# A change to a kernel

A Trainium2 kernel in Tile for eight cores. Each change is traced through the code before it is run; then its result is given, and at the end why.

## The inputs

From the reference program:

~~~python
D_MODEL = 1024
BATCH = 1
SEQ = 256
DEPTH = 2
D_MIX = D_MODEL
GROUP_W = D_MIX // 4
MLA_HEADS = 4
MLA_NOPE = 64
MLA_ROPE = 32
MLA_V = GROUP_W // MLA_HEADS
MLA_Q_LORA = 192
MLA_KV_LORA = 128
ML_HEADS = 4
ML_DH = GROUP_W // ML_HEADS
ML_CHUNK = 64
SC_CH = GROUP_W
SC_WIDTH = 3
DF_HEADS = 4
DF_V = GROUP_W // DF_HEADS
DF_DK = DF_V // 2
Q_BLOCK = 128
ROPE_THETA = 10000.0
N_EXPERTS = 16
N_GROUPS = 4
E_PER_GROUP = N_EXPERTS // N_GROUPS
TOPK_GROUPS = 1
TOP_K = 2
D_EXPERT = 256
DN_ALPHA = (2 * DEPTH) ** 0.25
DN_BETA = (8 * DEPTH) ** -0.25
LN_EPS = 1e-5
RMS_EPS = 1e-6
IN_SIZES = (
    MLA_Q_LORA, MLA_KV_LORA, MLA_ROPE,
    GROUP_W, GROUP_W, GROUP_W, ML_HEADS, ML_HEADS, GROUP_W,
    SC_CH, SC_CH, SC_CH,
    2 * DF_HEADS * DF_DK, 2 * DF_HEADS * DF_DK, DF_HEADS * DF_V,
)
IN_COLS = sum(IN_SIZES)
kernel_name = "hybrid_mla_mlstm_conv_diffattn_grouped_moe"
_drawn_inputs = setup_float32
def setup_float32(seed: int = 0) -> dict:
    key = jax.random.key(0)
    ks = iter(jax.random.split(key, 32))
    f32 = jnp.float32
    L = DEPTH
    def nrm(shape, scale):
        return jax.random.normal(next(ks), shape, f32) * scale
    def gain(shape):
        return 1.0 + nrm(shape, 0.02)
    return {
        "x": nrm((BATCH, SEQ, D_MODEL), 1.0),
        "c": nrm((BATCH, D_MODEL), 1.0),
        "w_ada": nrm((L, D_MODEL, 6 * D_MODEL), 0.5 * D_MODEL ** -0.5),
        "b_ada": nrm((L, 6 * D_MODEL), 0.02),
        "w_in": nrm((L, D_MODEL, IN_COLS), D_MODEL ** -0.5),
        "mla_g_q": gain((L, MLA_Q_LORA)),
        "mla_g_kv": gain((L, MLA_KV_LORA)),
        "mla_w_uq": nrm((L, MLA_Q_LORA, MLA_HEADS * (MLA_NOPE + MLA_ROPE)), MLA_Q_LORA ** -0.5),
        "mla_w_ukv": nrm((L, MLA_KV_LORA, MLA_HEADS * (MLA_NOPE + MLA_V)), MLA_KV_LORA ** -0.5),
        "ml_b_i": nrm((L, ML_HEADS), 0.1),
        "ml_b_f": jnp.linspace(3.0, 6.0, ML_HEADS, dtype=f32)[None, :] + nrm((L, ML_HEADS), 0.1),
        "sc_w": nrm((L, SC_WIDTH, SC_CH), SC_WIDTH ** -0.5),
        "df_lq1": nrm((L, DF_DK), 0.1),
        "df_lk1": nrm((L, DF_DK), 0.1),
        "df_lq2": nrm((L, DF_DK), 0.1),
        "df_lk2": nrm((L, DF_DK), 0.1),
        "df_g": gain((L, DF_V)),
        "w_out": nrm((L, D_MIX, D_MODEL), DN_BETA * D_MIX ** -0.5),
        "ln1_g": gain((L, D_MODEL)),
        "ln1_b": nrm((L, D_MODEL), 0.02),
        "w_router": nrm((D_MODEL, N_EXPERTS), D_MODEL ** -0.5),
        "b_router": nrm((N_EXPERTS,), 0.01),
        "w1": nrm((L, N_EXPERTS, D_MODEL, D_EXPERT), D_MODEL ** -0.5),
        "w3": nrm((L, N_EXPERTS, D_MODEL, D_EXPERT), D_MODEL ** -0.5),
        "w2": nrm((L, N_EXPERTS, D_EXPERT, D_MODEL), DN_BETA * D_EXPERT ** -0.5),
        "ln2_g": gain((L, D_MODEL)),
        "ln2_b": nrm((L, D_MODEL), 0.02),
    }
def setup_float32(seed=0):
    import zlib
    import numpy as np
    out = dict(_drawn_inputs(seed))
    spreads = {}
    factors = {'mla_g_q': 8.0,
     'mla_g_kv': 8.0,
     'mla_w_uq': 2.813,
     'ml_b_i': 3.382,
     'df_lq1': 5.457,
     'df_lk1': 4.554,
     'df_lq2': 8.0,
     'df_lk2': 6.02,
     'df_g': 8.0}
    for name, (base, spread) in spreads.items():
        noise = np.random.default_rng([zlib.crc32(name.encode()), seed]).standard_normal(out[name].shape)
        drawn = base * np.exp(spread * noise) if base else spread * noise
        out[name] = __import__('jax').numpy.asarray(drawn.astype(out[name].dtype))
    for name, factor in factors.items():
        out[name] = (out[name] * factor).astype(out[name].dtype)
    return out
def setup_inputs():
    return {k: jnp.asarray(v).astype(jnp.bfloat16) for k, v in setup_float32(0).items()}
~~~

## The kernel

This version passes the check below. Parts that the changes do not touch are left out, as marked.

~~~python
import math
import ml_dtypes
import numpy as np
from concourse import mybir
import concourse.bass as bass
AF = mybir.ActivationFunctionType
ALU = mybir.AluOpType
AX = mybir.AxisListType
BF = mybir.dt.bfloat16
F32 = mybir.dt.float32
HF = mybir.dt.float16
ALLC = ("core_a", "core_b", "hbm")
G8 = [list(range(8))]
L = 2
# ... lines 15 to 19 left out
MK, CC, DK, DKR, MQ, CH, MO, CB = 384, 448, 512, 576, 640, 704, 768, 832
DQ, DQR, MV, DV, GI, GF, NW = 896, 960, 1024, 1088, 1152, 1153, 1154
# ... lines 22 to 30 left out
    ident = np.eye(128, dtype=np.float32)
    perm = r ^ 16
    tri = (r[:, None] <= r[None, :]).astype(np.float32)
    full = np.where(r < 64, r, perm % 64)
# ... lines 35 to 65 left out
def kernel(tc, ins, outs):
    nc = tc.nc
    V, A, P, PE = nc.vector, nc.scalar, nc.gpsimd, nc.tensor
    pid = nc.partition_id()
    hh = pid // 2
    ss = pid % 2
# ... lines 72 to 83 left out
    ):
        def C(shape, dt, name):
            return cst.tile(shape, dt, name=name, tag=name)
        def W(shape, dt, name):
            return wts.tile(shape, dt, name=name, tag=name)
        def T(shape, dt, name, tag=None):
            return act.tile(shape, dt, name=name, tag=tag or name)
        def PS(name, dt=F32, shape=None):
            return psp.tile(shape or [128, 512], dt, name=name, tag="ps")
        def mm(out, lhsT, rhs, start, stop):
            return PE.matmul(out, lhsT=lhsT, rhs=rhs, start=start, stop=stop)
        def allgather(out, inp, pat, sizes=None):
            with tc.collective(replica_groups=G8, shared_outs=[out], sems=1) as cc:
                (r,) = cc.sems
                inc = cc.remote_dma_broadcast_einops(out, inp, remote_sem=r, repeat=pat, sizes=sizes)
                cc.wait_inc(r, inc, acquire=[out])
        def alltoall(out, inp, pat):
            with tc.collective(replica_groups=G8, shared_outs=[out], sems=1) as cc:
                (r,) = cc.sems
                inc = cc.remote_dma_broadcast_einops(out, inp, remote_sem=r, rearrange=pat)
                cc.wait_inc(r, inc, acquire=[out])
        NS = mybir.DependencyInfo(mybir.DependencyClass.NoSync, mybir.DependencyReason.DATA)
        SY = mybir.DependencyInfo(mybir.DependencyClass.Sync, mybir.DependencyReason.DATA)
        def after(later, earlier, info=None):
            tc.add_manual_dep(later.ins, earlier.ins.name, info or NS, reason="order")
# ... lines 109 to 119 left out
        gate_on = [None]
# ... lines 121 to 127 left out
        D = GD
        D2 = nc.scalar.dma_start
        cT = C([128, 8], BF, "cT")
        D(out=cT[:], in_=ins["c"].rearrange("b (k p) -> p (b k)", p=128), allow_slow_non_contiguous=True)
# ... lines 132 to 147 stand in the diff
        xin = C([32, 1024], BF, "xin")
        for s in range(2):
            D2(out=xin[16 * s : 16 * s + 16, :], in_=ins["x"][0, bass.ds(pid * 16 + 128 * s, 16), :])
        cb = C([128, 512], BF, "cb")
# ... lines 152 to 158 stand in the diff
        gif = [W([128, 8, 8], BF, f"gif{l}") for l in range(L)]
        def load_wi(l, d, part):
            src = ins["w_in"][l].rearrange("(k p) c -> p k c", p=128)
            def seg(dst, n, off):
                d(out=wi[l][:, :, dst : dst + n], in_=src[:, :, off], allow_slow_non_contiguous=True)
            hd = lambda base: bass.ds(hh * 64 + base, 64)
            if part == 0:
                seg(AKV, 128, slice(192, 320))
            if part == 1:
                seg(MV, 64, hd(864))
            if part == 2:
                seg(AQ, 192, slice(0, 192))
                seg(AKR, 32, slice(320, 352))
            if part == 4:
                seg(DV, 64, hd(2664))
                d(out=gif[l][:], in_=src[:, :, 1120:1128], allow_slow_non_contiguous=True)
            if part == 5:
                seg(DK, 64, hd(2408))
            if part == 6:
                seg(DQ, 64, hd(2152))
            if part == 7:
                seg(MK, 64, hd(608))
                seg(CC, 64, hd(1640))
            if part == 3:
                seg(MQ, 64, hd(352))
                seg(CH, 64, hd(1896))
                seg(CB, 64, hd(1384))
                seg(MO, 64, hd(1128))
# ... lines 187 to 189 left out
        def load_mla(l, d):
            d(out=wuq[l][:, 0, 0:96], in_=ins["mla_w_uq"][l, 0:128, bass.ds(hh * 96, 96)])
            d(out=wuq[l][0:64, 1, 0:96], in_=ins["mla_w_uq"][l, 128:192, bass.ds(hh * 96, 96)])
            d(out=wuk[l][:, 0:64], in_=ins["mla_w_ukv"][l, :, bass.ds(hh * 128, 64)])
            d(out=wuv[l][:, 64:128], in_=ins["mla_w_ukv"][l, :, bass.ds(hh * 128 + 64, 64)])
# ... lines 195 to 217 left out
        wr = C([128, 8, 16], BF, "wr")
        wrf = C([128, 8, 16], F32, "wrf")
        def load_mid(d):
# ... lines 221 to 227 stand in the diff
            d(out=mlb[:, :, 1:2], in_=ins["ml_b_f"][:, bass.ds(hh, 1)].unsqueeze(0).to_broadcast([128, 2, 1]), allow_slow_non_contiguous=True)
        def load_rope(d):
            d(out=cf[:], in_=cf_d[:, :])
            d(out=cb[:], in_=cb_d[:, 128:640])
        def load_own(d):
# ... lines 233 to 239 stand in the diff
        def load_last(d):
            d(out=brt[:], in_=ins["b_router"][:].unsqueeze(0).to_broadcast([128, 16]))
            d(out=wr[:], in_=ins["w_router"].rearrange("(k p) e -> p k e", p=128))
        lnW = [None, None]
# ... lines 244 to 251 stand in the diff
                li_ = P.tensor_tensor(lp[:, i], dfl[:, 2 * i, :].rearrange("p (l c) -> p l c", l=2), dfl[:, 2 * i + 1, :].rearrange("p (l c) -> p l c", l=2), ALU.mult)
            ls = C([128, 4], F32, "ls")
            ls_i = V.tensor_reduce(ls[:].rearrange("p (i l) -> p i l", i=2), lp[:], AX.X, ALU.add)
# ... lines 255 to 263 left out
        def load_wo(l, d):
            for j, half, base in ((0, 0, 256), (0, 1, 0), (1, 0, 768), (1, 1, 512)):
                d(
                    out=wo[l][64 * half : 64 * half + 64].rearrange("p (h j) c -> p h j c", j=2)[:, :, j, :],
                    in_=ins["w_out"][l, base : base + 256, :].rearrange("(h p) c -> p h c", p=64),
# ... lines 269 to 279 stand in the diff
        for i, n in enumerate(["df_lq1", "df_lk1", "df_lq2", "df_lk2"]):
            P.dma_start(out=dfl[:, i, :], in_=ins[n].rearrange("l c -> (l c)").unsqueeze(0).to_broadcast([128, 64]))
        P.dma_start(out=stg[0:2, 0:64], in_=ins["df_g"][:, :])
        P.dma_start(out=stg[2:8, 64:128], in_=ins["sc_w"].rearrange("l j c -> (l j) c")[:, bass.ds(hh * 64, 64)])
# ... lines 284 to 302 left out
        def warm(n):
            for _ in range(n):
                mm(pwt[:], onesB[:], wz[:], True, True)
# ... lines 306 to 310 left out
        caf = C([128, 8], F32, "caf")
        V.tensor_tensor(caf[:], cr[:], cT[:], ALU.mult)
# ... lines 313 to 355 stand in the diff
            if vlast[0] is not None:
                after(i, vlast[0])
            vlast[0] = i
            return i
        def fill(n=99):
            for _ in range(n):
                if lazy:
                    chain(lazy.pop(0)())
        def wide16(eng, col, name, prev=None):
            t = C([128, 8, 32], HF, name)
            i = (A.copy if eng == "A" else P.tensor_copy)(t[:], wide(col))
            if prev is not None:
                after(i, prev)
            return t
# ... lines 370 to 373 left out
        def ln_stats(zh, zq, before=0, behind=0):
            warm(before)
            ps = PS("lnps")
# ... lines 377 to 382 left out
        def ln_var(ps):
            m2 = T([128, 32], F32, "m2")
            A.activation(m2[:], ps[:, 0:32], AF.Square)
            return m2
        def ln_rs(ps, m2, half):
            var = T([128, 32], F32, "var")
            chain(V.tensor_tensor(var[:], ps[:, 32:64], m2[:], ALU.subtract))
            lv = T([128, 32], F32, "lv")
            actf(lv[:], var[:], AF.Ln, bias=epsln[:])
            rs16 = T([128, 32], HF, "rs16")
            if half:
                actf(rs16[:], lv[:], AF.Exp, scale=-0.5)
# ... lines 395 to 416 stand in the diff
        def exact_ln(zz, g, b, out):
            def queue(mb, rs):
                zc = T([128, 8, 32], F32, "zc")
                zg = T([128, 8, 32], F32, "zg")
                t = T([128, 8, 32], F32, "aff")
                lazy.append(lambda: V.tensor_tensor(zc[:], zz[:], tokens(mb[:]), ALU.subtract))
                lazy.append(lambda: V.tensor_tensor(zg[:], zc[:], wide(g), ALU.mult))
                lazy.append(lambda: V.tensor_tensor(t[:], zg[:], tokens(rs[:]), ALU.mult))
                lazy.append(lambda: V.tensor_tensor(out[:], t[:], wide(b), ALU.add))
            return queue
# ... lines 427 to 430 left out
        pca = C([128, 2], F32, "pca")
        start = tc.manual_schedule(engines={mybir.EngineType.PE})
        start.__enter__()
        def bias0():
# ... lines 435 to 441 stand in the diff
        zh = T([128, 8, 32], HF, "zh")
        zq = T([128, 8, 32], BF, "zq")
        xpv = xps[:, 0:256].rearrange("p (k t) -> p k t", k=8)
        vlast[0] = oi
        chain(V.tensor_copy(zh[:], xpv))
        square(zh, zq, 0, 8)
        zz = T([128, 8, 32], F32, "zzu", "zzA")
        lazy.append(lambda: V.tensor_copy(zz[:], xpv))
        start.__exit__(None, None, None)
        gate_on[0] = oi
# ... lines 452 to 455 left out
        cc0 = tc.collective(replica_groups=G8, shared_outs=[full0[:], u_first[:]], sems=2)
        c0 = cc0.__enter__()
        inc0 = c0.remote_dma_broadcast_einops(full0[:], own0[:], remote_sem=c0.sems[0], repeat="R p f -> S p R f")
        c0.wait_inc(c0.sems[0], inc0, acquire=[full0[:]])
        pcb = C([128, 16], F32, "pcb")
# ... lines 461 to 463 left out
        for l in range(L):
            uo = T([128, 8, 32], HF, "uo")
            uf = T([128, 8, 32], F32, "uf")
            if l == 0:
                ps = ln_stats(zh, zq, 0, 4)
                fill(1)
                m2 = ln_var(ps)
                mb = T([128, 32], F32, "mb", "mb0")
                chain(V.tensor_copy(mb[:], ps[:, 0:32]))
                _, rs = ln_rs(ps, m2, False)
# ... lines 474 to 476 left out
                chain(V.tensor_tensor(zn[:], zc[:], tokens(rs[:]), ALU.mult))
                zs = T([128, 8, 32], F32, "aff")
                chain(V.scalar_tensor_tensor(zs[:], wide(flat0[:, 8:16]), 1.0, zn[:], ALU.add, ALU.mult))
# ... lines 480 to 486 stand in the diff
                load_wi(0, D, 5)
# ... lines 488 to 495 stand in the diff
            u = u_first if l == 0 else T([128, 8, 8, 32], HF, "u", "ubig")
            uflat, uoflat = u[:].rearrange("p r k t -> p r (k t)"), uo[:].rearrange("p k t -> p (k t)")
            if l == 0:
                inc0 = c0.remote_dma_broadcast_einops(uflat, uoflat, remote_sem=c0.sems[1], repeat="R p f -> S p R f")
                c0.wait_inc(c0.sems[1], inc0, acquire=[u[:]])
# ... lines 501 to 506 left out
            if l == 1:
                after(A.copy(wi[l][:, :, AKRR : AKRR + 32], wi[l][:, :, AKR : AKR + 32]), lnexp[0])
                copies(lnexp[0])
# ... lines 510 to 531 stand in the diff
            sqh_i = A.activation(sqh[:, 0, :], pa[:, 0:96], AF.Square)
            sqd_i = V.tensor_tensor(sqh[:, 1, :], sqa[:], sqh[:, 0, :], ALU.subtract)
            ssa = PS("ssa")
            for q in range(2):
                mm(ssa[:, 0:32], onesB[:], sqh[:, q, 0:32], q == 0, q == 1)
            for q in range(2):
# ... lines 538 to 544 stand in the diff
            rsa = T([128, 64], F32, "rsa")
            rsa_i = actf(rsa[:], lna[:], AF.Exp, scale=-0.5)
            ko = T([128, 3, 32], F32, "ko")
# ... lines 548 to 561 stand in the diff
            kx = T([128, 2, 3, 32], HF, "kx")
            chain(V.tensor_copy(kx[:, 0], ko[:]))
            gate_on_ko = gate_on[0] = chain(V.tensor_tensor(kx[:, 1], ko[:], kx[:, 0], ALU.subtract))
            if l == 0:
                queues = [[], []]
                load_mla(0, lambda **k: queues[0].append(k))
                load_wi(0, lambda **k: queues[1].append(k), 7)
# ... lines 569 to 583 stand in the diff
                late_params(ul_i, sqh_i, gate_on_ko)
                copies(rsa_i)
            def kall(i, q):
# ... lines 587 to 619 stand in the diff
            fa = T([128, 2], F32, "fa")
            A.activation(fa[:], icf[:, :, 1], AF.Abs)
# ... lines 622 to 631 left out
            V.tensor_copy(hl[:, 0, 0, :], icf[:, :, 0])
# ... lines 633 to 644 stand in the diff
            for t in range(2):
# ... lines 646 to 768 left out
            sxp = PS("sxp")
            for t in range(2):
# ... lines 771 to 776 stand in the diff
            A.activation(sqF[0:64, :], ofp[0:64, 0:128], AF.Square)
            vps = PS("vps")
# ... lines 779 to 808 left out
            aps = PS("aps")
            for t in range(2):
# ... lines 811 to 818 stand in the diff
            y_done.append(A.copy(yv(64, 0), s8(ops[64:128, 0:128])))
# ... lines 820 to 824 left out
            after(V.scalar_tensor_tensor(c2[64:128, :], uc[64:128, 1:129], pd[64:128, 3 + 3 * l : 4 + 3 * l], c1[64:128, :], ALU.mult, ALU.add), am_i)
# ... lines 826 to 845 stand in the diff
                for hj in range(8):
# ... lines 847 to 852 left out
                        hj == 7,
# ... lines 854 to 864 stand in the diff
            hw = lambda col: col.unsqueeze(2).to_broadcast([128, 4, 32])
            vlast[0] = None
            for i in range(2):
                hs = slice(4 * i, 4 * i + 4)
                chain(V.tensor_tensor(gm[:, hs, :], mxps[i][:, 0:128].rearrange("p (k t) -> p k t", k=4), hw(mrest[2][:, hs]), ALU.mult))
# ... lines 870 to 899 stand in the diff
            rtp = PS("rtp")
            for k in range(8):
# ... lines 902 to 907 stand in the diff
            lg = T([32, 16], F32, "lg")
# ... lines 909 to 952 left out
            for e in range(2):
                for f in range(2):
                    hps_ = [PS("hp"), PS("hp")]
                    for q, w in ((0, w1), (1, w3)):
                        for k in range(8):
# ... lines 958 to 969 stand in the diff
                    last_silu = actf(si[:], hps_[0][:, 0:256], AF.Silu)
# ... lines 971 to 989 left out
            for dd in range(4):
# ... lines 991 to 995 left out
                for i in range(2):
                    c = 64 * (dd % 2) + 32 * i
                    dst = fo[dd // 2][:, :, c : c + 32]
                    srcv = op[i][:, 0:256].rearrange("p (s t) -> p s t", s=8)
# ... lines 1000 to 1011 stand in the diff
                    mm(rp[i][:, 0:128], ident, fr[i][:, r, 0:128], r == 0, r == 7)
            full1 = C([128, 8, 6], F32, "mfull1") if l == 0 else None
            with tc.collective(replica_groups=G8, shared_outs=[f[:] for f in fr + [full1] if f is not None], sems=3 - l) as cc:
                inc = [cc.remote_dma_broadcast_einops(fr[i][:], fo[i][:], remote_sem=cc.sems[i], rearrange="R p S f -> S p R f") for i in range(2)]
# ... lines 1016 to 1023 stand in the diff
            reduce(1)
            zh = T([128, 8, 32], HF, "zh")
            zq = T([128, 8, 32], BF, "zq")
            vlast[0] = None
            for i in range(2):
                hs = slice(4 * i, 4 * i + 4)
# ... lines 1030 to 1036 stand in the diff
                    lazy.append(lambda hs=hs, i=i: V.scalar_tensor_tensor(zz3[:, hs, :], zz2[:, hs, :], ALPHA, rp[i][:, 0:128].rearrange("p (k t) -> p k t", k=4), ALU.mult, ALU.add))
# ... lines 1038 to 1045 stand in the diff
            else:
                zz = T([128, 8, 32], BF, "zzu1", "zzO")
                ln_half(zh, zq, fnW[l][0], fnW[l][1], zz[:], None)
# ... lines 1049 to 1063 stand in the diff
~~~

## The check

Each version is built for the chip and then run in the instruction-level simulator with its race detector on. The run must end, and the outputs must be finite and agree with the reference within bounds. A version can fail by a data race, a semaphore race, a deadlock, NaN or inf, wrong values, a read of memory that it has not written, or a refusal by the build. The simulator fills memory that was never written with NaN and refuses most reads of bytes that still belong to an earlier tile. Tile gives a tile its slot at its first write; tiles of one tag take their slots in the order in which the code first writes them, while other ready work may be reordered; a deadlock over slots is found when the kernel is built. The race detector takes semaphore waits and drains, with what follows from them, as order. Queue order serves between TensorE's matmuls and transposes, except in the row-tile case below; on another engine it does not order a compute instruction's write after an earlier compute instruction's read, whatever the distance. It also counts as data races, when nothing orders them, two engines on one PSUM bank and 32-partition quadrant, reads included; two matmuls from different row tiles of one tiling mode into one bank and quadrant; and two Pool instructions in which different Q7 cores both read or both write the same 16 partitions, the cores being counted from each operand's start partition. A wait on an engine's compute instruction covers its earlier compute instructions. Most reads of SBUF or PSUM bytes last written under another tensor's name are refused, padding included.

## Change 1, to the kernel above

~~~diff
--- before.py
+++ after.py
@@ -132,16 +132,15 @@
         identt = C([128, 128], BF, "identt")
         D(out=identt[:], in_=cb_d[:, 0:128])
         ident = identt[:]
-        wada = [
-            (wts.tile([128, 8, 256], BF, name=f"wada{l}", tag="wada"), wts.tile([128, 8, 512], BF, name=f"wadb{l}", tag="wadb")) for l in range(L)
-        ]
-        def load_ada(l, part, d):
-            n = 256 if part == 0 else 512
-            base = 256 * part if l == 1 else 2048 * part
-            step = 768 if l == 1 else n
+        wada = [wts.tile([128, 8, 256], BF, name="wada0", tag="wada")] + [wts.tile([128, 8, 768], BF, name="wada1", tag="wada1")]
+        wadk = W([128, 4096], BF, "wadk")
+        def load_ada(l, d):
             src = ins["w_ada"][l].rearrange("(k p) c -> p k c", p=128)
-            d(out=wada[l][part][:], in_=src[:, :, bass.ds(pid * step + base, n)])
-        load_ada(0, 0, D)
+            n = 768 if l == 1 else 256
+            d(out=wada[l][:], in_=src[:, :, bass.ds(pid * n, n)])
+        def load_adk(j, n, d):
+            d(out=wadk[:, 1024 * (j - 2) : 1024 * (j - 2 + n)], in_=ins["w_ada"][0, bass.ds(pid * 128, 128), 1024 * j : 1024 * (j + n)])
+        load_ada(0, D)
         bad = ins["b_ada"].rearrange("l (g c) -> l g c", c=128)
         stga = C([2, 128], BF, "stga")
         D(out=stga[:], in_=bad[0, bass.ds(pid * 2, 2), :])
@@ -152,7 +151,7 @@
         selF = [cb[:, 0:128], cb[:, 128:256]]
         stgb = C([16, 128], BF, "stgb")
         V.memset(stgb[:], 0.0)
-        stgc = C([64, 128], BF, "stgc")
+        stgc = C([96, 128], BF, "stgc")
         stg = C([8, 128], BF, "stg")
         V.memset(stg[:], 0.0)
         wi = [wts.tile([128, 8, NW], BF, name=f"wi{l}", tag="wi") for l in range(L)]
@@ -221,7 +220,6 @@
             d(out=stgb[0:2, :], in_=ins["mla_g_q"][:, 0:128])
             d(out=stgb[2:4, 0:64], in_=ins["mla_g_q"][:, 128:192])
             d(out=stgb[4:6, :], in_=ins["mla_g_kv"][:, :])
-            d(out=stgb[6:10, :], in_=bad[0, bass.ds(pid * 4 + 16, 4), :])
             d(out=stgb[10:16, :], in_=bad[1, bass.ds(pid * 6, 6), :])
             d(out=town[:], in_=to_d[bass.ds(pid, 1), :, :].rearrange("o p c -> (o p) c"))
             d(out=mlb[:, :, 0:1], in_=ins["ml_b_i"][:, bass.ds(hh, 1)].unsqueeze(0).to_broadcast([128, 2, 1]), allow_slow_non_contiguous=True)
@@ -233,7 +231,7 @@
             d(out=cs[:], in_=cs_d[bass.ds(ss, 1), :, :].rearrange("o p c -> (o p) c"))
         def load_mask(d):
             d(out=mk[:], in_=mk_d[bass.ds(ss, 1), :, :].rearrange("o p c -> (o p) c"))
-        pc = C([128, 64], F32, "pc")
+        pc = C([128, 96], F32, "pc")
         pd = C([128, 8], F32, "pd")
         neglam = C([128, 2], F32, "neglam")
         gdf = C([128, 2], F32, "gdf")
@@ -244,8 +242,8 @@
         fnW = [None, None]
         def ln_params():
             pp = PS("pp2", BF, [128, 1024])
-            PE.transpose(pp[:, 0:64], stgc[:], ident[0:64, 0:64])
-            after(V.tensor_copy(pc[:], pp[:, 0:64]), y_done_v[0])
+            PE.transpose(pp[:, 0:96], stgc[:], ident[0:96, 0:96])
+            after(V.tensor_copy(pc[:], pp[:, 0:96]), y_done_v[0])
         def late_params(prev, aprev, last):
             lp = C([128, 2, 2, 32], F32, "lp")
             for i in range(2):
@@ -269,11 +267,10 @@
                 )
         w1 = [W([128, 2, 8, 256], BF, f"w1_{l}") for l in range(L)]
         w3 = [W([128, 2, 8, 256], BF, f"w3_{l}") for l in range(L)]
-        w2 = [W([128, 2, 2, 1024], BF, f"w2_{l}") for l in range(L)]
-        def load_up(l, d):
-            for e in range(2):
-                d(out=w1[l][:, e], in_=ins["w1"][l, e].rearrange("(k p) f -> p k f", p=128))
-                d(out=w3[l][:, e], in_=ins["w3"][l, e].rearrange("(k p) f -> p k f", p=128))
+        w2 = [wts.tile([128, 2, 2, 1024], BF, name=f"w2_{l}", tag="w2") for l in range(L)]
+        def load_up(l, e, d):
+            d(out=w1[l][:, e], in_=ins["w1"][l, e].rearrange("(k p) f -> p k f", p=128))
+            d(out=w3[l][:, e], in_=ins["w3"][l, e].rearrange("(k p) f -> p k f", p=128))
         def load_down(l, d):
             for e in range(2):
                 d(out=w2[l][:, e], in_=ins["w2"][l, e].rearrange("(t p) c -> p t c", p=128))
@@ -313,43 +310,47 @@
         ca = C([128, 8, 2], HF, "ca")
         V.tensor_copy(ca[:, :, 0], caf[:])
         V.tensor_tensor(ca[:, :, 1], caf[:], ca[:, :, 0], ALU.subtract)
+        cak = C([128, 2], HF, "cak")
+        V.tensor_copy(cak[:].unsqueeze(1), ca[:, bass.ds(pid, 1), :])
         def wide(col):
             return col.unsqueeze(2).to_broadcast([128, 8, 32])
         lnexp = [None]
         y_done_v = [None]
-        def mods_own(l, parts, tag, mid=None):
-            n = sum((2, 4)[q] for q in parts)
+        def mods_own(chunks, bias, tag, mid=None):
+            n = len(chunks)
             own = C([128, n], F32, f"mown{tag}")
             ps = PS(f"mps{tag}")
-            i = 0
-            for q in parts:
-                for c in range((2, 4)[q]):
-                    for k in range(8):
-                        mm(ps[:, 2 * i : 2 * i + 2], wada[l][q][:, k, 128 * c : 128 * c + 128], ca[:, k, :], k == 0, k == 7)
-                    i += 1
+            for i, (w, c) in enumerate(chunks):
+                for k in range(8):
+                    mm(ps[:, 2 * i : 2 * i + 2], w[:, k, 128 * c : 128 * c + 128], ca[:, k, :], k == 0, k == 7)
             if mid:
                 mid()
             V.tensor_reduce(own[:], ps[:, 0 : 2 * n].rearrange("p (j i) -> p j i", i=2), AX.X, ALU.add)
-            bias = pca[:] if tag == "0a" else pcb[:, 6:10] if l == 0 else pcb[:, 10:16]
             oi = V.tensor_tensor(own[:], own[:], bias, ALU.add)
             return own, oi
+        def mods_part(j, n, tag):
+            ps = PS(f"mks{tag}")
+            for i in range(8 * n):
+                c = 1024 * (j - 2) + 128 * i
+                mm(ps[:, 2 * i : 2 * i + 2], wadk[:, c : c + 128], cak[:], True, True)
+            own = C([128, 8 * n], F32, f"mpart{tag}")
+            return own, V.tensor_reduce(own[:], ps[:, 0 : 16 * n].rearrange("p (j i) -> p j i", i=2), AX.X, ALU.add)
+        def mods_sum(parts, j, n, tag):
+            full = C([128, 8 * n], F32, f"mfull{tag}")
+            V.tensor_reduce(full[:], parts.rearrange("p r j -> p j r"), AX.X, ALU.add)
+            V.tensor_tensor(full[:], full[:], pc[:, 64 + 8 * (j - 2) : 64 + 8 * (j - 2 + n)], ALU.add)
+            return [full[:, 8 * i : 8 * i + 8] for i in range(n)]
         def mods_pack(dst, own, n):
             V.tensor_copy(dst[:, :, 0:n], own[:].unsqueeze(1).to_broadcast([128, 8, n]))
             return V.tensor_tensor(dst[:, :, n : 2 * n], own[:].unsqueeze(1).to_broadcast([128, 8, n]), dst[:, :, 0:n], ALU.subtract)
-        def mods_full(full, js, tag):
-            flat = full[:].rearrange("p r i -> p (r i)")
-            m = {j: flat[:, 8 * i : 8 * i + 8] for i, j in enumerate(js)}
-            for j in (1, 4):
-                if j in m:
-                    one = C([128, 8], F32, f"one{j}{tag}")
-                    V.tensor_scalar(one[:], m[j], 1.0, None, ALU.add)
-                    m[j] = one[:]
-            return m
-        def mods_unpack(src, js, tag):
-            n = len(js)
-            full = C([128, 8, n], F32, f"mfull{tag}")
-            V.tensor_tensor(full[:], src[:, :, 0:n], src[:, :, n : 2 * n], ALU.add)
-            return mods_full(full, js, tag)
+        def plus_one(col, name):
+            one = C([128, 8], F32, name)
+            P.tensor_scalar(one[:], col, 1.0, None, ALU.add)
+            return one[:]
+        def wide_plus_one(col, name):
+            t = C([128, 8, 32], HF, name)
+            P.tensor_scalar(t[:], wide(col), 1.0, None, ALU.add)
+            return t
         lazy = []
         vlast = [None]
         def chain(i):
@@ -395,22 +396,21 @@
             rs = T([128, 32], F32, "rs")
             lnexp[0] = actf(rs[:], lv[:], AF.Exp, scale=-0.5)
             return rs16, rs
-        def ln_half(zh, zq, gW, bW, out16, exact, before=0, behind=0):
+        def ln_half(zh, zq, gW, bW, out16, exact, before=0, behind=0, fills=1):
             ps = ln_stats(zh, zq, before, behind)
-            fill(1)
+            fill(fills)
             m2 = ln_var(ps)
+            rs16, rs = ln_rs(ps, m2, True)
             mb16 = T([128, 32], HF, "mb16")
             chain(V.tensor_copy(mb16[:], ps[:, 0:32]))
             zc16 = T([128, 8, 32], HF, "zc16")
             chain(V.tensor_tensor(zc16[:], zh[:], tokens(mb16[:]), ALU.subtract))
-            rs16, rs = ln_rs(ps, m2, True)
             zg16 = T([128, 8, 32], HF, "zg16")
             chain(V.tensor_tensor(zg16[:], zc16[:], gW[:], ALU.mult))
             if exact is not None:
                 mb = T([128, 32], F32, "mb", f"mb{len(lazy) % 2}")
                 chain(V.tensor_copy(mb[:], ps[:, 0:32]))
                 exact(mb, rs)
-                fill(1)
             t16 = T([128, 8, 32], HF, "t16")
             chain(V.tensor_tensor(t16[:], zg16[:], tokens(rs16[:]), ALU.mult))
             return chain(V.tensor_tensor(out16, t16[:], bW[:], ALU.add))
@@ -435,7 +435,7 @@
             pps = PS("pps", BF, [128, 1024])
             PE.transpose(pps[:, 0:2], stga[:], ident[0:2, 0:2])
             V.tensor_copy(pca[:], pps[:, 0:2])
-        own0, oi = mods_own(0, [0], "0a", bias0)
+        own0, oi = mods_own([(wada[0], 0), (wada[0], 1)], pca[:], "0a", bias0)
         xps = PS("xps", BF, [128, 1024])
         for k in range(8):
             PE.transpose(xps[:, 32 * k : 32 * k + 32], xin[:, 128 * k : 128 * k + 128], ident[0:32, 0:32])
@@ -480,7 +480,7 @@
                 hi_i = chain(V.tensor_tensor(uo[:], zs[:], wide(flat0[:, 0:8]), ALU.add))
                 lazy.append(lambda: V.tensor_tensor(uf[:], zs[:], wide(flat0[:, 0:8]), ALU.add))
             else:
-                hi_i = ln_half(zh, zq, scW, shW, uo[:], exact_ln(zz, u_sc, u_sh, uf), 0, 8)
+                hi_i = ln_half(zh, zq, scW, shW, uo[:], exact_ln(zz, u_sc, u_sh, uf), 0, 8, 2)
             gate_on[0] = hi_i
             if l == 0:
                 load_wi(0, D, 4)
@@ -488,8 +488,6 @@
                 load_rope(D)
                 load_wi(0, D, 6)
                 load_own(D)
-            else:
-                load_wi(1, D, 3)
             ul = T([128, 8, 32], HF, "ul")
             fill()
             ul_i = chain(V.tensor_tensor(ul[:], uf[:], uo[:], ALU.subtract))
@@ -510,22 +508,65 @@
             else:
                 after(V.tensor_copy(wi[l][:, :, AKRR : AKRR + 32], wi[l][:, :, AKR : AKR + 32]), hi_i)
             pu, pl = PS("pa"), PS("pa")
-            for dst, uu in ((pu, uo), (pl, ul)):
+            def low_rank(dst, uu):
                 for i, c0 in enumerate((AKV, AQ, AQ1)):
                     for k in range(8):
                         mm(dst[:, 32 * i : 32 * i + 32], wi[l][:, k, c0 : c0 + 128], uu[:, k, :], k == 0, k == 7)
+            low_rank(pu, uo)
             pas = T([128, 96], F32, "pas")
             A.copy(pas[:], pu[:, 0:96])
+            ut = T([128, 8, 256], HF, "ut", "utbig")
+            uq = T([128, 8, 128], HF, "uq")
+            def token_copies():
+                for t in range(2):
+                    chain(
+                        V.tensor_copy(
+                            ut[:, :, 128 * t : 128 * t + 128].rearrange("p k (r a) -> p k r a", r=8),
+                            u[:].rearrange("p r k t -> p k r t")[:, :, :, 16 * t : 16 * t + 16],
+                        )
+                    )
+            def query_copy():
+                chain(
+                    V.tensor_copy(
+                        uq[:].rearrange("p k (r a) -> p k r a", r=8),
+                        u[:].rearrange("p r k t -> p k r t")[:, :, :, bass.ds(ss * 16, 16)],
+                    )
+                )
+            def utok(k, t):
+                return ut[:, k, 128 * t : 128 * t + 128]
+            def uall(k):
+                return u[:, :, k, :].rearrange("p r (s a) -> p s r a", s=2)
+            def projT(out, c0):
+                for k in range(8):
+                    mm(out, wi[l][:, k, c0 : c0 + 128], uall(k), k == 0, k == 7)
+            def projQ(out, c0):
+                for k in range(8):
+                    mm(out, wi[l][:, k, c0 : c0 + 128], uq[:, k, :], k == 0, k == 7)
+            pv, p3, pqd = PS("pv"), PS("p3"), PS("pqd")
+            def values():
+                for t in range(2):
+                    for k in range(8):
+                        mm(pv[:, 130 * t : 130 * t + 130], utok(k, t), wi[l][:, k, MV : MV + 130], k == 0, k == 7)
+            vlast[0] = ul_i
+            if l == 1:
+                for i in range(2):
+                    chain(V.tensor_copy(wi[l][:, :, GI + i : GI + i + 1], gif[l][:, :, bass.ds(hh + 4 * i, 1)]))
+                token_copies()
+                query_copy()
+                values()
+            low_rank(pl, ul)
             pa = T([128, 96], F32, "pa")
-            pa_i = V.tensor_tensor(pa[:], pas[:], pl[:, 0:96], ALU.add)
-            after(pa_i, ul_i)
+            pa_i = chain(V.tensor_tensor(pa[:], pas[:], pl[:, 0:96], ALU.add))
             if l == 0:
                 ppb = PS("ppb", BF, [128, 1024])
                 PE.transpose(ppb[:, 0:16], stgb[:], ident[0:16, 0:16])
                 PE.transpose(ppb[:, 16:24], stg[:], ident[0:8, 0:8])
                 after(V.tensor_copy(pcb[:], ppb[:, 0:16]), pa_i)
                 after(V.tensor_copy(pd[:], ppb[:, 16:24]), pa_i)
-            warm(3)
+            if l == 0:
+                warm(3)
+            else:
+                projT(p3[:, 0:256], DK)
             sqa = T([128, 96], F32, "sqa")
             sqh = T([128, 2, 96], BF, "sqh")
             A.activation(sqa[:], pa[:, 0:96], AF.Square)
@@ -538,7 +579,10 @@
                 mm(ssa[:, 32:64], onesB[:], sqh[:, q, 32:64], q == 0, False)
             for q in range(2):
                 mm(ssa[:, 32:64], onesH[:], sqh[:, q, 64:96], False, q == 1)
-            warm(2 if l else 4)
+            if l == 0:
+                warm(4)
+            else:
+                projQ(pqd[:, 0:128], DQ)
             lna = T([128, 64], F32, "lna")
             actf(lna[:, 0:32], ssa[:, 0:32], AF.Ln, bias=epsr[:], scale=1.0 / 128.0)
             actf(lna[:, 32:64], ssa[:, 32:64], AF.Ln, bias=epsr[:], scale=1.0 / 192.0)
@@ -548,14 +592,8 @@
             vlast[0] = None
             chain(sqd_i)
             chain(V.tensor_tensor(ko[64:128, 2, :], pa[64:128, 64:96], town[64:128, :], ALU.mult))
-            ut = T([128, 8, 256], HF, "ut", "utbig")
-            for t in range(2):
-                ut_i = chain(
-                    V.tensor_copy(
-                        ut[:, :, 128 * t : 128 * t + 128].rearrange("p k (r a) -> p k r a", r=8),
-                        u[:].rearrange("p r k t -> p k r t")[:, :, :, 16 * t : 16 * t + 16],
-                    )
-                )
+            if l == 0:
+                token_copies()
             chain(V.scalar_tensor_tensor(ko[:, 0, :], pa[:, 0:32], pcb[:, 4 + l : 5 + l], rsa[:, 0:32], ALU.mult, ALU.mult))
             chain(V.scalar_tensor_tensor(ko[:, 1, :], pa[:, 32:64], pcb[:, l : 1 + l], rsa[:, 32:64], ALU.mult, ALU.mult))
             chain(V.scalar_tensor_tensor(ko[0:64, 2, :], pa[0:64, 64:96], pcb[0:64, 2 + l : 3 + l], rsa[0:64, 32:64], ALU.mult, ALU.mult))
@@ -569,15 +607,15 @@
                 load_mask(lambda **k: queues[1].append(k))
                 load_wi(0, lambda **k: queues[1].append(k), 3)
                 for i, n in enumerate(["ln1_g", "ln1_b", "ln2_g", "ln2_b"]):
+                    if i == 0:
+                        queues[0].append(dict(out=stgc[64:96, :], in_=bad[0, 16:48, :]))
                     queues[0].append(dict(out=stgc[16 * i : 16 * i + 16, :], in_=ins[n].rearrange("l (k c) -> (l k) c", c=128)))
-                for i in range(10):
+                for i in range(12):
                     for q in queues:
                         if i < len(q):
                             D(**q[i])
-                load_ada(0, 1, D)
+                load_adk(2, 1, D)
             load_wo(l, D)
-            if l == 0:
-                load_last(D)
             ka = T([128, 8, 2, 3, 32], HF, "ka")
             allgather(ka[:].rearrange("p r q i t -> p r (q i t)"), kx[:].rearrange("p q i t -> p (q i t)"), "R p f -> S p R f")
             if l == 0:
@@ -587,33 +625,18 @@
                 return ka[:, :, q, i, :].rearrange("p r (s a) -> p s r a", s=2)
             def kown(i, q):
                 return ka[:, :, q, i, bass.ds(ss * 16, 16)]
-            def uall(k):
-                return u[:, :, k, :].rearrange("p r (s a) -> p s r a", s=2)
-            for i in range(2):
-                after(V.tensor_copy(wi[l][:, :, GI + i : GI + i + 1], gif[l][:, :, bass.ds(hh + 4 * i, 1)]), ut_i if l == 0 else hi_i)
-            uq = T([128, 8, 128], HF, "uq")
-            V.tensor_copy(
-                uq[:].rearrange("p k (r a) -> p k r a", r=8),
-                u[:].rearrange("p r k t -> p k r t")[:, :, :, bass.ds(ss * 16, 16)],
-            )
-            def utok(k, t):
-                return ut[:, k, 128 * t : 128 * t + 128]
-            def projT(out, c0):
-                for k in range(8):
-                    mm(out, wi[l][:, k, c0 : c0 + 128], uall(k), k == 0, k == 7)
-            def projQ(out, c0):
-                for k in range(8):
-                    mm(out, wi[l][:, k, c0 : c0 + 128], uq[:, k, :], k == 0, k == 7)
-            yT = T([128, 8, 40], HF, "yT")
+            if l == 0:
+                for i in range(2):
+                    chain(V.tensor_copy(wi[l][:, :, GI + i : GI + i + 1], gif[l][:, :, bass.ds(hh + 4 * i, 1)]))
+                query_copy()
+            yT = T([128, 8, 48], HF, "yT")
             y_done = []
             def yv(lo, j):
                 return yT[lo : lo + 64, :, 16 * j : 16 * j + 16]
             def s8(ap):
                 return ap.rearrange("p (s a) -> p s a", a=16)
-            pv = PS("pv")
-            for t in range(2):
-                for k in range(8):
-                    mm(pv[:, 130 * t : 130 * t + 130], utok(k, t), wi[l][:, k, MV : MV + 130], k == 0, k == 7)
+            if l == 0:
+                values()
             pvv = pv[:, 0:260].rearrange("p (t c) -> p t c", t=2)
             icf = T([128, 2, 2], F32, "icf")
             V.tensor_tensor(icf[:], pvv[:, :, 128:130], mlb[:, l, :].unsqueeze(1).to_broadcast([128, 2, 2]), ALU.add)
@@ -633,12 +656,12 @@
             V.tensor_tensor(hl[:, 0, 1, :], icf[:, :, 0], hl[:, 0, 0, :], ALU.subtract)
             V.tensor_copy(hl[:, 1, 0, :], lf[:])
             V.tensor_tensor(hl[:, 1, 1, :], lf[:], hl[:, 1, 0, :], ALU.subtract)
-            p3 = PS("p3")
-            projT(p3[:, 0:256], DK)
+            if l == 0:
+                projT(p3[:, 0:256], DK)
             k3 = T([128, 256], HF, "k3")
             V.tensor_tensor(k3[:], p3[:, 0:256], TK3, ALU.mult)
-            pqd = PS("pqd")
-            projQ(pqd[:, 0:128], DQ)
+            if l == 0:
+                projQ(pqd[:, 0:128], DQ)
             qd = T([128, 128], HF, "qd")
             V.tensor_tensor(qd[:], pqd[:, 0:128], TQF, ALU.mult)
             rps = PS("rps")
@@ -771,6 +794,9 @@
                 mm(sxp[:, 128 * t : 128 * t + 128], k1[:, 128 * t : 128 * t + 128], q16[:], True, True)
             if l == 0:
                 conv_inputs()
+            if l == 0:
+                own2, _ = mods_part(2, 1, "2")
+                y_done.append(mods_pack(yT[:, :, 32:48], own2, 8))
             ofp = PS("ofp")
             for t in range(2):
                 mm(ofp[:, 0:128], vt[:, t, 64:192], af[:, 128 * t : 128 * t + 128], t == 0, t == 1)
@@ -811,8 +837,6 @@
                 mm(aps[:, 128 * t : 128 * t + 128], pm[:, 128 * t : 128 * t + 128], dg[:], True, True)
             am = T([128, 256], HF, "am")
             am_i = V.tensor_copy(am[:], aps[:, 0:256])
-            if l == 0:
-                own0b, _ = mods_own(0, [1], "0b")
             ops = PS("ops")
             for t in range(2):
                 mm(ops[:, 0:128], vm[:, t, :], am[:, 128 * t : 128 * t + 128], t == 0, t == 1)
@@ -826,20 +850,35 @@
             c3 = T([128, 128], F32, "c3")
             V.scalar_tensor_tensor(c3[64:128, :], uc[64:128, 0:128], pd[64:128, 2 + 3 * l : 3 + 3 * l], c2[64:128, :], ALU.mult, ALU.add)
             P.tensor_tensor(yv(64, 1), s8(c3[64:128, :]), s8(cbt[64:128, :]), ALU.mult)
-            if l == 0:
-                y_done.append(mods_pack(yT[:, :, 32:40], own0b, 4))
+            gate_on[0] = y_done
+            ny = 48 if l == 0 else 32
+            yR = T([128, 8, ny], HF, f"yR{l}", "yR")
+            alltoall(yR[:], yT[:, :, 0:ny], "R p S f -> S p R f")
+            if l == 0:
+                load_adk(3, 2, D)
+                load_last(D)
+                load_up(0, 0, D)
+                load_adk(5, 1, D)
+                m2p = C([128, 8, 8], F32, "m2p")
+                V.tensor_tensor(m2p[:], yR[:, :, 32:40], yR[:, :, 40:48], ALU.add)
+                mrest = {2: mods_sum(m2p[:], 2, 1, "2")[0]}
             else:
                 mrest = m1
-            gate_on[0] = y_done
-            ny = 40 if l == 0 else 32
-            yR = T([128, 8, ny], HF, f"yR{l}", "yR")
-            alltoall(yR[:], yT[:, :, 0:ny], "R p S f -> S p R f")
-            if l == 0:
-                mrest = mods_unpack(yR[:, :, 32:40], [2, 3, 4, 5], "0b")
             warm(5)
             if l == 0:
-                y_done_v[0] = y_done[1]
+                y_done_v[0] = y_done[2]
                 ln_params()
+            full34 = C([128, 8, 16], F32, "mgot34")
+            full5 = C([128, 8, 8], F32, "mgot5")
+            u2 = T([128, 8, 8, 32], HF, "u2", "ubig")
+            if l == 0:
+                ccu = tc.collective(replica_groups=G8, shared_outs=[full34[:], u2[:], full5[:]], sems=3)
+            else:
+                ccu = tc.collective(replica_groups=G8, shared_outs=[u2[:]], sems=1)
+            cu = ccu.__enter__()
+            def gather(i, out, inp):
+                inc = cu.remote_dma_broadcast_einops(out, inp, remote_sem=cu.sems[i], repeat="R p f -> S p R f")
+                cu.wait_inc(cu.sems[i], inc, acquire=[out])
             mxps = [PS("mxp"), PS("mxp")]
             for dt in range(8):
                 mxp = mxps[dt // 4][:, 32 * (dt % 4) : 32 * (dt % 4) + 32]
@@ -854,11 +893,11 @@
                     )
                     if dt == 0 and hj == 0:
                         gate_on[0] = mx0 = mx_i
-                        load_up(l, D)
-            if l == 0:
-                after(A.copy(wrf[:], wr[:]), y_done[0])
+                        if l == 1:
+                            load_up(1, 0, D)
+                            load_up(1, 1, D)
+            if l == 0:
                 lnW[0] = [wide16("A", pc[:, 16 * i : 16 * i + 8], f"lnW0{i}", mx0) for i in (0, 1)]
-                m4W, m3W = wide16("P", mrest[4], "m4W", mx0), wide16("P", mrest[3], "m3W", mx0)
             gm = T([128, 8, 32], F32, "gm")
             zh = T([128, 8, 32], HF, "zh")
             zq = T([128, 8, 32], BF, "zq")
@@ -870,30 +909,36 @@
                 chain(V.scalar_tensor_tensor(zh[:, hs, :], zz[:, hs, :], ALPHA, gm[:, hs, :], ALU.mult, ALU.add))
                 square(zh, zq, 4 * i, 4 * i + 4)
             zz1 = T([128, 8, 32], F32, "zz1", "zzB")
-            wm = [T([128, 8, 16], F32, f"wm{i}") for i in range(2)]
-            wx = [T([128, 16], F32, f"wx{i}") for i in range(2)]
-            for i, j in ((0, 4), (1, 3)):
-                w_i = P.tensor_tensor(wm[i][:], wrf[:], mrest[j].unsqueeze(2).to_broadcast([128, 8, 16]), ALU.mult)
-                after(w_i, mx0)
             zz2 = T([128, 8, 32], F32, "zz2", "zzC")
             lazy.append(lambda: V.scalar_tensor_tensor(zz1[:], zz[:], ALPHA, gm[:], ALU.mult, ALU.add))
             zh2 = T([128, 8, 32], HF, "zh2")
             zq2 = T([128, 8, 32], BF, "zq2")
-            ln_half(zh, zq, lnW[l][0], lnW[l][1], zh2[:], exact_ln(zz1, pc[:, 8 * l : 8 * l + 8], pc[:, 16 + 8 * l : 24 + 8 * l], zz2), 3, 6)
+            ln_half(zh, zq, lnW[l][0], lnW[l][1], zh2[:], exact_ln(zz1, pc[:, 8 * l : 8 * l + 8], pc[:, 16 + 8 * l : 24 + 8 * l], zz2), 1, 1 if l == 0 else 4)
             square(zh2, zq2, 0, 8)
+            if l == 0:
+                own34, _ = mods_part(3, 2, "34")
+                gather(0, full34[:], own34[:])
+                m3, m4 = mods_sum(full34[:], 3, 2, "34")
+                mrest.update({3: m3, 4: plus_one(m4, "one4")})
+                m4W, m3W = wide_plus_one(m4, "m4W"), wide16("P", m3, "m3W")
+                after(A.copy(wrf[:], wr[:]), lnexp[0])
+                warm(2)
+            wm = [T([128, 8, 16], F32, f"wm{i}") for i in range(2)]
+            for i, j in ((0, 4), (1, 3)):
+                P.tensor_tensor(wm[i][:], wrf[:], mrest[j].unsqueeze(2).to_broadcast([128, 8, 16]), ALU.mult)
+            u2o = T([128, 8, 32], HF, "u2o")
+            row = []
+            gate_on[0] = u2_i = ln_half(zh2, zq2, m4W, m3W, u2o[:], lambda mb, rs: row.extend((mb, rs)), 0, 2, 2)
+            fill()
             wsp = PS("wsp")
             for i in range(2):
                 for k in range(8):
                     mm(wsp[0:32, 16 * i : 16 * i + 16], onesF[:, 0:32], wm[i][:, k, :], k == 0, k == 7)
             wsum = T([32, 32], F32, "wsum")
             A.copy(wsum[:], wsp[0:32, 0:32])
-            u2o = T([128, 8, 32], HF, "u2o")
-            row = []
-            gate_on[0] = u2_i = ln_half(zh2, zq2, m4W, m3W, u2o[:], lambda mb, rs: row.extend((mb, rs)), 0, 6)
-            fill()
+            warm(1)
             tab[0] = table(SILU, lnexp[0])
-            u2 = T([128, 8, 8, 32], HF, "u2", "ubig")
-            allgather(u2[:].rearrange("p r k t -> p r (k t)"), u2o[:].rearrange("p k t -> p (k t)"), "R p f -> S p R f")
+            gather(1 - l, u2[:].rearrange("p r k t -> p r (k t)"), u2o[:].rearrange("p k t -> p (k t)"))
             fnW[l] = [wide16("P", pc[:, 32 + 16 * i + 8 * l : 40 + 16 * i + 8 * l], f"fnW{l}{i}", u2_i) for i in (0, 1)]
             if l == 0:
                 lnW[1] = [wide16("P", pc[:, 16 * i + 8 : 16 * i + 16], f"lnW1{i}", u2_i) for i in (0, 1)]
@@ -902,6 +947,11 @@
                 mm(rtp[0:32, 0:16], zz2[:, k, :], wm[0][:, k, :], k == 0, k == 7)
             for i in range(2):
                 mm(rtp[0:32, 16 + i : 17 + i], row[i][0:1, :], onesF[0:1, 0:1], True, True)
+            if l == 0:
+                own5, _ = mods_part(5, 1, "5")
+                gather(2, full5[:], own5[:])
+                mrest[5] = mods_sum(full5[:], 5, 1, "5")[0]
+            ccu.__exit__(None, None, None)
             warm(2)
             rcol = T([32, 2], F32, "rcol")
             V.tensor_copy(rcol[:], rtp[0:32, 16:18])
@@ -958,12 +1008,17 @@
                             hp_i = mm(hps_[q][:, 0:256], w[l][:, e, k, 128 * f : 128 * f + 128], u2[:, :, k, :], k == 0, k == 7)
                             if e == 0 and f == 0 and q == 0 and k == 0:
                                 gate_on[0] = hp_i
+                                if l == 0:
+                                    load_up(0, 1, D)
                                 load_down(l, D)
                                 if l == 0:
-                                    load_ada(1, 0, D)
-                            if l == 0 and e == 1 and f == 1 and q == 0 and k == 0:
+                                    load_ada(1, D)
+                            if l == 0 and e == 1 and f == 0 and q == 0 and k == 0:
                                 gate_on[0] = hp_i
-                                load_ada(1, 1, D)
+                                load_wi(1, D, 0)
+                                load_wi(1, D, 2)
+                                for i in (4, 1, 5):
+                                    load_wi(1, D, i)
                     if e == 0 and f == 1:
                         gates_out()
                     si = T([128, 256], HF, f"si{e}{f}", f"si{f}")
@@ -1000,12 +1055,6 @@
                     m5 = mrest[5][:, 2 * dd + i : 2 * dd + i + 1]
                     fo_done.append(A.activation(dst, srcv, AF.Copy, scale=m5) if i else V.tensor_scalar(dst, srcv, m5, None, ALU.mult))
             gate_on[0] = fo_done[6:]
-            if l == 0:
-                load_wi(1, D, 0)
-                load_wi(1, D, 2)
-                load_mla(1, D)
-                for i in (1, 4, 5, 6, 7):
-                    load_wi(1, D, i)
             rp = [PS("rp"), PS("rp")]
             def reduce(i):
                 for r in range(8):
@@ -1016,8 +1065,13 @@
                 for i in range(2):
                     cc.wait_inc(cc.sems[i], inc[i], acquire=[fr[i][:]])
                 if l == 0:
-                    own1, _ = mods_own(1, [0, 1], "1")
+                    own1, own1_i = mods_own([(wada[1], c) for c in range(6)], pcb[:, 10:16], "1")
                     warm(3)
+                    gate_on[0] = own1_i
+                    load_wi(1, D, 6)
+                    load_wi(1, D, 7)
+                    load_wi(1, D, 3)
+                    load_mla(1, D)
                     inc = cc.remote_dma_broadcast_einops(full1[:], own1[:], remote_sem=cc.sems[2], repeat="R p f -> S p R f")
                     cc.wait_inc(cc.sems[2], inc, acquire=[full1[:]])
             reduce(0)
@@ -1030,7 +1084,8 @@
                 chain(V.scalar_tensor_tensor(zh[:, hs, :], zz2[:, hs, :], ALPHA, rp[i][:, 0:128].rearrange("p (k t) -> p k t", k=4), ALU.mult, ALU.add))
                 square(zh, zq, 4 * i, 4 * i + 4)
             if l == 0:
-                m1 = mods_full(full1, [0, 1, 2, 3, 4, 5], "1")
+                flat1 = full1[:].rearrange("p r i -> p (r i)")
+                m1 = {j: flat1[:, 8 * j : 8 * j + 8] for j in range(6)}
                 zz3 = T([128, 8, 32], F32, "zz3", "zzB")
                 for i in range(2):
                     hs = slice(4 * i, 4 * i + 4)
@@ -1038,8 +1093,9 @@
                 zz = T([128, 8, 32], F32, "zzu0", "zzA")
                 zhx = T([128, 8, 32], HF, "zh2")
                 zqx = T([128, 8, 32], BF, "zq2")
-                lx = ln_half(zh, zq, fnW[l][0], fnW[l][1], zhx[:], exact_ln(zz3, pc[:, 32:40], pc[:, 48:56], zz), 3, 6)
-                scW, shW = wide16("P", m1[1], "scW"), wide16("P", m1[0], "shW")
+                lx = ln_half(zh, zq, fnW[l][0], fnW[l][1], zhx[:], exact_ln(zz3, pc[:, 32:40], pc[:, 48:56], zz), 0, 4, 2)
+                scW, shW = wide_plus_one(m1[1], "scW"), wide16("P", m1[0], "shW")
+                m1[1], m1[4] = plus_one(m1[1], "one11"), plus_one(m1[4], "one41")
                 m4W, m3W = wide16("P", m1[4], "m4W1", lx), wide16("P", m1[3], "m3W1", lx)
                 square(zhx, zqx, 0, 8)
                 zh, zq = zhx, zqx
@@ -1049,15 +1105,21 @@
             if l == 0:
                 u_sh, u_sc = m1[0], m1[1]
         pe_order.__exit__(None, None, None)
-        xo = T([32, 1024], BF, "xo")
+        xo = T([32, 2, 512], BF, "xo")
         for q in range(2):
             ops2 = PS("ops2", BF, [128, 1024])
             for k in range(4):
                 PE.transpose(ops2[0:32, 128 * k : 128 * k + 128], zz[:, 4 * q + k, :], ident)
             if q == 0:
-                V.tensor_copy(xo[:, 0:512], ops2[0:32, 0:512])
+                V.tensor_copy(xo[:, 0, :], ops2[0:32, 0:512])
             else:
-                A.copy(xo[:, 512:1024], ops2[0:32, 0:512])
-        fin = T([128, 2, 1024], BF, "fin")
-        allgather(fin[:], xo[:], "R (s a) f -> S (R a) s f", {"s": 2})
-        nc.sync.dma_start(out=outs[0].rearrange("b (s p) d -> p (b s) d", s=2), in_=fin[:])
+                A.copy(xo[:, 1, :], ops2[0:32, 0:512])
+        fin = [T([128, 2, 512], BF, f"fin{q}") for q in range(2)]
+        with tc.collective(replica_groups=G8, shared_outs=[fin[0][:], fin[1][:]], sems=2) as cc:
+            inc = [
+                cc.remote_dma_broadcast_einops(fin[q][:], xo[:, q, :], remote_sem=cc.sems[q], repeat="R (s a) f -> S (R a) s f", sizes={"s": 2})
+                for q in range(2)
+            ]
+            for q in range(2):
+                cc.wait_inc(cc.sems[q], inc[q], acquire=[fin[q][:]])
+                nc.sync.dma_start(out=outs[0].rearrange("b (s p) d -> p (b s) d", s=2)[:, :, 512 * q : 512 * q + 512], in_=fin[q][:])
~~~

### Trace

1. Hunks in diff order.
   - `wada` becomes two tiles (256 and 768 columns); `wadk` [128,4096] is new, loaded by `load_adk`.
   - `stgc` grows to 96 rows, `pc` to 96 columns, and `ln_params` transposes 96 rows. The `stgb[6:10]` load goes.
   - `w2` moves to shared tag "w2"; `load_up` takes one expert.
   - `cak`, `mods_part`, `mods_sum`, `plus_one`, `wide_plus_one` are new; `mods_full` and `mods_unpack` go.
   - `ln_half` is reordered and takes `fills`.
   - `low_rank` splits; `pv`, `p3`, `pqd`, `ut`, `uq` move earlier, and for l=1 they are written earlier.
   - Queue loop runs to 12; `yT` is 48 wide; chunk 2 rides the all-to-all; one collective `ccu` carries chunks 3, 4, 5 and `u2`.
   - Weight loads for layer 1 move. The final gather is split into two halves.

2. `cak`. `cT` is loaded as "b (k p) -> p (b k)", so `ca[p, k, :]` holds row 128k+p as a high and low pair. `ca[:, bass.ds(pid, 1), :]` is [128,1,2] and `cak[:].unsqueeze(1)` is [128,1,2]. `load_adk` fetches rows `bass.ds(pid * 128, 128)`, so partition p of `wadk` is row 128·pid+p. The contraction rows agree. Both sides are SBUF on VectorE, and `ca` is written just above.

3. `mods_part` indices. For (2,1): c = 0, 128, ..., 896; bytes come from `load_adk(2, 1, D)`, which fills columns 0:1024. For (3,2): c = 1024 to 2944, loaded by `load_adk(3, 2, D)` into 1024:3072. For (5,1): c = 3072 to 3968, loaded into 3072:4096. Every column read has a traced load before it. The output is at most 32 fp32 columns, inside one 2 KiB bank. Each matmul is its own group with start and stop both True. Does a later start clear an earlier group's bits harmfully? The Trainium skill's PSUM page says first_mm clears bits and not data, and no earlier column is accumulated again, so the data stay.

4. Chunk 2 in the all-to-all. `mods_pack(yT[:, :, 32:48], own2, 8)` writes 32:40 as fp16 high and 40:48 as the remainder, broadcast over the 8 destinations. After "R p S f -> S p R f", `yR[p, r, 32:48]` holds core r's partial. `m2p = yR[:, :, 32:40] + yR[:, :, 40:48]` is [128,8,8], and the reduce over "p r j -> p j r" sums the 8 cores. The arithmetic is right so far.

5. Bias for chunk 2. `mods_sum` continues: `V.tensor_tensor(full[:], full[:], pc[:, 64 + 8 * (j - 2) : 64 + 8 * (j - 2 + n)], ALU.add)`. With j=2, n=1 it reads `pc[:, 64:72]`. The intended content is `bad[0, 16:48, :]` staged in `stgc[64:96, :]`; row 16 is column 2048, which is chunk 2, so the mapping is right. Who writes `pc` before this read? The only printed writer is in `ln_params`: `after(V.tensor_copy(pc[:], pp[:, 0:96]), y_done_v[0])`. The definition of `ln_params` issues nothing until it is called.

6. Order of call, l=0. After `alltoall(yR[:], ...)` the code executes, in sequence: `load_adk(3, 2, D)`, `load_last(D)`, `load_up(0, 0, D)`, `load_adk(5, 1, D)`, the `m2p` add, then `mrest = {2: mods_sum(m2p[:], 2, 1, "2")[0]}`. Only after that come `warm(5)` and
   `if l == 0: y_done_v[0] = y_done[2]; ln_params()`.
   So the read of `pc[:, 64:72]` is traced before the write of `pc`. Could an earlier call of `ln_params` exist? Its body passes `y_done_v[0]` to `after`, which uses `earlier.ins.name`; `y_done_v` is `[None]` until this very assignment, so an earlier call would fail on None. Could the tracker put the copy first anyway? Dependencies are recorded from the order of tracing: a read followed by a write gives write-after-read, which holds the copy behind the read. Nothing turns it into the wanted read-after-write.
   In the old version the sequence was safe because `mods_unpack` took its biases from `own0b`, through `pcb[:, 6:10]`, written early by the `ppb` copy; `pc` was first read in the `lnW[0]` lines, after `ln_params`.

7. What the read meets. `pc` is a constant tile with its own tag, declared by `pc = C([128, 96], F32, "pc")`, with no memset in the printed lines. At this instruction no byte of it has been written under that name. This is independent of the schedule: l=0 always runs this branch. Tile gives the tile its slot at the first write, so the tile has no written slot at the read. Whether the build objects or the simulator finds NaN fill, the cause is a read before any write. The sum feeds `mrest[2]` and `gm`, and hence the output.

8. Later `mods_sum` calls. (3,2) reads `pc[:, 72:88]` and (5,1) reads `pc[:, 88:96]`; both follow `ln_params()`, so only chunk 2 is affected.

9. Staging of `stgc[64:96]`. `queues[0]` holds the four printed `load_mla` copies plus five, `queues[1]` seven (2 + 1 + 4), if no hidden copy is added; `range(12)` covers them. The transpose of 96 rows writes 96 bf16 columns, legal in `pp` of 1024.

10. The split projections. `token_copies`, `query_copy` and `values` run before `low_rank(pl, ul)` at l=1 and after `ko` or the gather at l=0; in each case `ut` and `uq` are written before `values` or `projQ` reads them, and `gif` is copied into `GI`, `GF` before `values`. The slot count of tag "ps" is in a left-out line, so an eighth-bank deadlock cannot be tested.

11. Collectives. For l=0 `gather` uses semaphores 0 (`full34`), 1 - l = 1 (`u2`), 2 (`full5`); for l=1 only index 0. Three distinct semaphores match `sems=3` and one matches `sems=1`, so no sharing appears.

12. Final gather. `xo[:, q, :]` is written per half, `fin[q]` is [128,2,512], and the two stores cover columns 0:512 and 512:1024. Each store follows its own `wait_inc`, which acquires the tile.

13. Weighing. The early bias read in steps 5 to 7 is certain on every schedule. Slot pressure on "ps", and on "w2" whose buffer count is hidden, are only possible. The forecast is that the version fails by reading `pc` before it has been written.

Verdict before the run: it reads memory that it has not written, or goes out of bounds (chance of passing: 4 in 100).

### Result

The version read memory that it had not written, or went out of bounds.

~~~text
concourse.bass_interp.WorkerFailure: Worker process crashed during simulation: 1 (exit code 1), 2 (exit code 1), 3 (exit code 1), 4 (exit code 1), 5 (exit code 1), 7 (exit code 1)
Worker 1 raised RuntimeError: Attempt to read data for sbuf tensor pc_163 (id: 36) accessed memory that's uninitialized
(The other workers' errors are in this exception's `raised`, and on stderr.)
~~~

## Trying a fix

Steps 5 to 7 found this fault: worker 1's uninitialized read of `pc_163` is the bias read `pc[:, 64:72]` in `mods_sum`. The repair must trace the `pc` copy first; moving that sum below `ln_params()` does it and leaves TensorE's order unchanged.

~~~diff
--- before.py
+++ after.py
@@ -862,5 +862,4 @@
                 m2p = C([128, 8, 8], F32, "m2p")
                 V.tensor_tensor(m2p[:], yR[:, :, 32:40], yR[:, :, 40:48], ALU.add)
-                mrest = {2: mods_sum(m2p[:], 2, 1, "2")[0]}
             else:
                 mrest = m1
@@ -869,4 +868,5 @@
                 y_done_v[0] = y_done[2]
                 ln_params()
+                mrest = {2: mods_sum(m2p[:], 2, 1, "2")[0]}
             full34 = C([128, 8, 16], F32, "mgot34")
             full5 = C([128, 8, 8], F32, "mgot5")
~~~

The copy of all 96 columns into `pc` is now traced before the sum, so the read waits for it. `mrest` is first used later, in `gm`, and no tile or bank is added. The build already succeeded, which makes a slot deadlock unlikely. The remaining risk is a second fault, such as a race or a wrong value, in the parts of the large change that no core had reached. Chance of passing: 79 in 100.

The patched version passed the check.

The pass confirms that the bias read of chunk 2 now follows the `pc` copy, and that nothing else in the change fails the check; the patched version was not run on a chip. The patch cures the fault and gives up no part of the change. Moving `y_done_v[0] = y_done[2]` and `ln_params()` together ahead of the sum, inside the earlier layer-0 branch, would also put the copy before the read.

## Why change 1 failed

The rule is that no read may come before the write it needs. It is from the check and the message; Tile takes dependencies from the order in which the code writes the instructions. Before the change the biases of chunk 2 came through `pcb[:, 6:10]`.

A chip would meet the fault too: by the code, the add would take whatever bytes SBUF holds there as the bias, and `mrest[2]` multiplies the mixer output. That is not run.

The trace in hindsight. Steps 5 to 7 decided it: the bias range, its sole printed writer in `ln_params`, and a call placed after the read. The recount holds: j=2, n=1 gives 64 to 72; the calls for (3,2) and (5,1) read 72:88 and 88:96, after `ln_params()`. Step 6's argument that an earlier call would fail on None also holds if `after` runs as printed.

Step 9's counts rest partly on left-out lines after the four printed `load_mla` copies, as it says. Step 10 left the "ps" slots open, and step 13 those of "w2"; the patched version has the same tiles and tags, so its pass settles both for the build and the simulator.

To carry over. When a change moves a constant into a staged parameter tile, find the call that fills that tile and check that it is written in the code before the first new read, since Tile will order a later fill behind the read.
